# A change to a kernel

A Trainium2 kernel in raw Bass. Each change is traced through the code before it is run; then its result is given, and at the end why.

## The inputs

From the reference program:

~~~python
D_MODEL = 1024
BATCH = 1
SEQ = 256
DEPTH = 2
CHUNK = 64
BRANCH_W = 512
N_BRANCH = 3
EPS = 1e-6
SG_BLOCK = 128
SG_GROUPS = 4
SG_GROUP_W = BRANCH_W // SG_GROUPS
MLA_HEADS = 8
MLA_NOPE = 64
MLA_ROPE = 32
MLA_QK = MLA_NOPE + MLA_ROPE
MLA_V = 64
MLA_Q_RANK = 256
MLA_KV_RANK = 128
ROPE_THETA = 10000.0
Q_BLOCK = 128
GLA_HEADS = 4
GLA_DK = 64
GLA_DV = 128
GLA_GATE_RANK = 16
GLA_TAU = 16.0
SPLITS = (BRANCH_W, BRANCH_W, BRANCH_W,
          MLA_Q_RANK, MLA_KV_RANK, MLA_ROPE, MLA_HEADS * MLA_V,
          GLA_HEADS * GLA_DK, GLA_HEADS * GLA_DK, GLA_HEADS * GLA_DV,
          GLA_GATE_RANK, GLA_HEADS * GLA_DV,
          N_BRANCH * D_MODEL)
IN_COLS = sum(SPLITS)
DEPTH_2 = 1
HEAD_DIM = 64
GRID_W = 64
N_MEM = 256
NA_HEADS = 6
NA_WIN_ROWS = 8
NA_WIN_COLS = 16
ML_HEADS = 4
ML_CHUNK = 64
GDN_HEADS = 6
GDN_CHUNK = 64
CONV_K = 5
N_DIR = 2
XA_HEADS = 4
XA_HEAD_DIM = D_MODEL // XA_HEADS
D_FF = 4 * D_MODEL
NA_WIDTH = NA_HEADS * HEAD_DIM
def setup_inputs(seed=0):
    out = dict(first_inputs(seed))
    for name, value in second_inputs(seed + 1).items():
        if name != "x":
            out[name + "_2"] = value
    return out
def setup_inputs(seed=0):
    import zlib
    import numpy as np
    out = dict(_drawn_inputs(seed))
    spreads = {}
    factors = {'sg_ln_g': 8.0,
     'sg_ln_b': 8.0,
     'sg_b': 7.864,
     'mla_cq_g': 8.0,
     'mla_ckv_g': 8.0,
     'mla_q_g': 8.0,
     'mla_k_g': 8.0,
     'gla_o_g': 5.069,
     'norm_mix_w_2': 3.162,
     'na_rel_bias_2': 8.0,
     'ml_i_bias_2': 64.0,
     'ml_norm_w_2': 28.445,
     'gdn_norm_w_2': 8.0,
     'norm_xa_w_2': 8.0,
     'norm_mem_w_2': 8.0,
     'norm_ffn_w_2': 11.812,
     'norm_out_w_2': 8.13}
    for name, (base, spread) in spreads.items():
        noise = np.random.default_rng([zlib.crc32(name.encode()), seed]).standard_normal(out[name].shape)
        drawn = base * np.exp(spread * noise) if base else spread * noise
        out[name] = jnp.asarray(drawn.astype(out[name].dtype))
    for name, factor in factors.items():
        out[name] = (out[name] * factor).astype(out[name].dtype)
    return out
~~~

## The kernel

This version passes the check below. Parts that the changes do not touch are left out, as marked.

~~~python
from contextlib import ExitStack
import numpy as np
import concourse.bass as bass
from concourse import mybir
from concourse.alu_op_type import AluOpType as ALU
F32 = mybir.dt.float32
F32R = mybir.dt.float32r
I32 = mybir.dt.int32
I8 = mybir.dt.int8
ACT = mybir.ActivationFunctionType
X = mybir.AxisListType.X
P = 128
S = 256
T = S // P
D = 1024
KD = D // P
BANK = 512
EPS = 1e-6
# ... lines 19 to 23 left out
CH = 64
# ... lines 25 to 43 left out
NH, HD, GW = 6, 64, 64
MLH = 4
GNH = 6
# ... lines 47 to 63 left out
def bc(ap, pos, n):
    dims = [list(d) for d in ap.ap]
    dims.insert(pos, [0, n])
    return bass.AP(tensor=ap.tensor, offset=ap.offset, ap=dims)
def build(nc, A, out):
    ctx = ExitStack()
    with ctx:
# ... lines 71 to 74 left out
        def ev(name):
            if name not in sems:
                sems[name] = ctx.enter_context(nc.semaphore(name))
            return sems[name]
        def told(ins, name):
            if isinstance(name, tuple):
                sem, value = name
            else:
                made[name] = made.get(name, 0) + 1
                sem, value = ev(name), made[name]
            ins.then_inc(sem, 1)
            return sem, value
        def done(eng, ins, name):
            eng.wait_ge(*told(ins, name))
        xT = sb("xT", [P, KD, S])
        xn = sb("xn", [P, T * D])
# ... lines 91 to 95 left out
        arena = sb("arena", [P, ARENA_W])
        arena_r = nc.alloc_sbuf_tensor_at("arena_r", [P, ARENA_W], F32R, offset=nc.sbuf_base - 4 * ARENA_W)
        tiny = sb("tiny", [P, 544])
        ident = sb("ident", [P, P])
# ... lines 100 to 102 left out
        sel = sb("sel", [MLH, MLH, CH])
        cols = sb("cols", [P, R_END])
        rin = sb("rin", [P, 32])
        rout = sb("rout", [P, 32])
        rtmp = sb("rtmp", [P, 32])
        ssq = sb("ssq", [P, 32])
# ... lines 109 to 119 left out
        own_eye = sb("own_eye", [P, CH])
        band = sb("band", [P, GW])
        psum = ctx.enter_context(nc.psum_tensor("psum", [P, 8, BANK], F32))
        def at(where, off, *shape):
            n = int(np.prod(shape))
            ap = where[:, off:off + n]
            if len(shape) == 1:
                return ap
            names = "abcde"[:len(shape)]
            return ap.rearrange("p (%s) -> p %s" % (" ".join(names), " ".join(names)),
                                **dict(zip(names[1:], shape[1:])))
# ... lines 131 to 187 left out
        gd_kbT = at(arena, 1536, T, 2, 3, P)
        gd_x = at(arena, 1536, T, 2, 2, GNH // 2, CH)
        gd_u = at(arena, 1536, T, 2, GNH, HD)
        gd_kb = at(arena, 3072, T, 2, GNH, HD)
        gd_inv = at(arena, 4608, T, 2, GNH, CH)
# ... lines 193 to 199 stand in the diff
        gd_st = at(arena, 7680, 4, 2, 3, HD)
        gd_ks = at(arena, 9216, T, 2, GNH, HD)
        gd_kbe = proj2[:, :, 0:768].rearrange("p t (d h n) -> p t d h n", d=2, h=GNH)
        gd_vb = proj2[:, :, C_MLQ:C_MLQ + 768].rearrange("p t (d h n) -> p t d h n", d=2, h=GNH)
        gd_vn = at(arena, 15744, T, 2, GNH, HD)
        mem_sq = at(arena, 9216, D)
# ... lines 206 to 209 left out
        ml_row = at(arena, 12288, 2, 2, S)
        ml_max = at(arena, 13312, 3, 2, S)
        ml_n = at(arena, 12288, T, 2, MLH, HD + 1)
        ml_c = at(arena, 13328, 2, 4, 2, HD + 1)
        ml_T = at(arena, 14848, 4, S)
        ml_k = at(arena, 15872, T, 2, MLH, HD)
        ml_p = at(arena, 20352, T, 2, MLH, CH)
        ml_v = at(arena, 21376, T, MLH, HD + 1)
# ... lines 218 to 224 left out
        y2 = at(xn, 0, T, D)
# ... lines 226 to 231 left out
        ml_g = at(tiny, 256, T, 8)
        ml_m = at(tiny, 272, 2, 5)
# ... lines 234 to 243 left out
        mem = at(xn, 0, T, D)
        mem_diag = at(arena, 10240, T, P)
        xk_T = proj2[:, :, C_MLQ:C_MLQ + D]
        x_v = proj2[:, :, 0:D]
# ... lines 248 to 250 left out
        out_g = at(arena, 18432, D)
# ... lines 252 to 283 left out
        def copied(eng, *names):
            for b in sorted({where[n][0] for n in names}):
                eng.wait_ge(bank_free[b], max(where[n][1] for n in names if where[n][0] == b))
        def free(name):
            return bank_free[where[name][0]], where[name][1]
# ... lines 289 to 293 left out
        def w_cols(w, c0, n, more=False):
            rows_ = KD // CHUNKS
            for c in range(CHUNKS):
                src = w[c * rows_ * P:(c + 1) * rows_ * P, c0:c0 + n].rearrange("(k p) n -> p k n", p=P)
                if more:
                    i = len(chunks) - CHUNKS + c
                    parts, k, width = chunks[i]
                    chunks[i] = (parts + [(width, n, src)], k, width + n)
                else:
                    chunks.append(([(0, n, src)], rows_, n))
        def w_rows(w, r0):
            for c in range(CHUNKS):
                chunks.append(([(0, D, w[r0 + c * P:r0 + (c + 1) * P, :].rearrange("(k p) n -> p k n", p=P))], 1, D))
# ... lines 307 to 344 left out
        def _(pe):
# ... lines 346 to 378 left out
            def rms_row(i):
                def stage():
                    pe.wait_ge(ev("rx_ready"), i + 1)
                    b = open_bank(pe, ("rx_row", i))
                    for t in range(T):
                        m = mm(b[:, t * P:(t + 1) * P], rx[:, t:t + 1].to_broadcast([P, P]), ident[:, :], start=True, stop=True)
# ... lines 385 to 509 left out
            for l in range(DEPTH):
# ... lines 511 to 584 left out
                for t in range(T):
                    b = pv[t]
                    for pr in range(MH // 2):
                        for k in range(t + 1):
                            for z in range(2):
                                h = 2 * pr + z
                                src = pT[:, 0, h, :] if t == 0 else pT[:, 1 + h // 4, 2 * (h % 4) + k, :]
# ... lines 592 to 734 left out
            def decay_rows(t):
                def stage():
                    pe.wait_ge(ev("second_const"), 1)
# ... lines 738 to 755 left out
            def scaled_key_turns():
                pe.wait_ge(ev("gdkb_ready"), 1)
                for t in range(T):
                    for d in range(2):
                        flat = gd_kb[:, t, d, :, :].rearrange("p h n -> p (h n)")
# ... lines 761 to 788 left out
            def memory_turns(*gs):
                pe.wait_ge(ev("diag_ready"), 1)
# ... lines 791 to 859 left out
            def window_turns(t):
                pe.wait_ge(ev("nap_ready"), 6 * (t + 1))
                for q in range(3):
                    flat = na_s[t][:, :, :, :].rearrange("p z r n -> p (z r n)")
# ... lines 864 to 1093 left out
        def _(dve):
            V = nc.vector
            def v(ins, name="dve"):
                done(dve, ins, name)
            def vf(ins, name="dve"):
                told(ins, name)
            def rsqrt(n):
                r, y, z = rin[:, 0:n], rout[:, 0:n], rtmp[:, 0:n]
                v(V.tensor_scalar(y.bitcast(I32), r.bitcast(I32), 1, None, ALU.arith_shift_right))
                v(V.tensor_scalar(y.bitcast(I32), y.bitcast(I32), -1.0, float(RSQRT_GUESS), ALU.mult, ALU.add))
                for _ in range(3):
                    v(V.tensor_tensor(z, y, y, ALU.mult))
                    v(V.scalar_tensor_tensor(out=z, in0=z, scalar=-0.5, in1=r, op0=ALU.mult, op1=ALU.mult))
                    v(V.scalar_tensor_tensor(out=y, in0=z, scalar=1.5, in1=y, op0=ALU.add, op1=ALU.mult))
            lo_next = [0]
            def weights_lo(n):
                for _ in range(n):
# ... lines 1111 to 1113 left out
                    V.tensor_tensor(chunk_view(ring_lo, RAW, c), chunk_view(ring, RAW, c), plain(chunk_view(ring_hi, RING_HI, c)),
                                    ALU.subtract).then_inc(ev("wlo_ready"), 1)
# ... lines 1116 to 1151 left out
            def low(name, b, dst_lo, dst_hi, scale):
                hi_seen[0] += 1
                dve.wait_ge(ev("hi_made"), hi_seen[0])
                ins = V.scalar_tensor_tensor(out=dst_lo, in0=b, scalar=scale, in1=plain(dst_hi), op0=ALU.mult, op1=ALU.subtract)
# ... lines 1156 to 1172 left out
            for l in range(DEPTH):
# ... lines 1174 to 1307 left out
                vf(V.tensor_tensor(gl_la, gl_la, gl_b, ALU.subtract), "la_ready")
# ... lines 1309 to 1331 left out
                v(V.tensor_tensor(gl_b, b, gl_b, ALU.subtract), free(("gbl", l)))
# ... lines 1333 to 1345 left out
                for n in range(1, 3):
                    for pr in range(2):
                        c = 2 * (n - 1) + pr
                        c0 = (n % 2) * BANK + (n // 2) * 256 + pr * P
                        ins = V.scalar_tensor_tensor(out=gl_st[:, n, pr, :], in0=gl_st[:, n - 1, pr, :], scalar=gdec[:, c:c + 1],
# ... lines 1351 to 1354 left out
                for t in range(T):
                    n = ("gatt", l, t)
                    b = full(dve, n, 2)
                    for z in range(2):
                        ins = V.tensor_tensor(gl_att[:, t, 2 * z:2 * z + 2, :],
# ... lines 1360 to 1387 left out
                for t in range(T):
                    hi_seen[0] += 1
                    dve.wait_ge(ev("hi_made"), hi_seen[0])
                    vf(V.scalar_tensor_tensor(out=yT[:, 1, 1, :, t * P:(t + 1) * P], in0=y0T[:, :, t * P:(t + 1) * P], scalar=BRANCH_SCALE[0],
                                             in1=plain(yT[:, 1, 0, :, t * P:(t + 1) * P]), op0=ALU.mult, op1=ALU.subtract), "lo_made")
                dve.wait_ge(ev("glsq_ready"), l + 1)
                v(V.tensor_reduce(ssq[:, 0:8], at(arena, RC + 1024, 8, P), X, ALU.add))
                v(V.tensor_scalar(rin[:, 0:8], ssq[:, 0:8], 1.0 / GDV, EPS, ALU.mult, ALU.add))
                weights_lo(1)
                rsqrt(8)
                o3 = at(arena, RC, 8, P)
                v(V.tensor_tensor(o3, o3, bc(rout[:, 0:8], 2, P), ALU.mult))
# ... lines 1400 to 1407 left out
                def low_merged(q):
                    m = merged[:, 2 * q:2 * q + 2, :]
                    dve.wait_ge(ev("mhi_ready"), 4 * l + q + 1)
                    vf(V.scalar_tensor_tensor(out=hT[:, 1, 2 * q:2 * q + 2, :], in0=m, scalar=0.5, in1=plain(hT[:, 0, 2 * q:2 * q + 2, :]),
                                             op0=ALU.mult, op1=ALU.subtract), "mlo_ready")
# ... lines 1413 to 1459 left out
            def conv_taps(*columns):
# ... lines 1461 to 1463 left out
                for k in (0, 1, 3, 4):
                    o = k - 2
                    lo, hi = max(0, -o), S - max(0, o)
                    for j in columns:
# ... lines 1468 to 1470 left out
                        summed[j] = told(V.scalar_tensor_tensor(out=dst[:, lo:hi], in0=b[:, lo + o:hi + o], scalar=tap(k, j),
# ... lines 1472 to 1484 left out
            def decay_logs():
                dve.wait_ge(ev("spln_ready"), 1)
                v(V.scalar_tensor_tensor(out=gd_g, in0=sp[:, :, 8:20], scalar=0.0, in1=spl[:, :, 8:20], op0=ALU.max, op1=ALU.add))
                v(V.tensor_scalar(gd_g, gd_g, -1.0, None, ALU.mult))
                vf(V.tensor_tensor(gd_g, gd_g, bc(a_log, 1, T), ALU.mult))
                vf(V.scalar_tensor_tensor(out=sp[:, :, 0:8], in0=sp[:, :, 0:8], scalar=0.0, in1=spl[:, :, 0:8], op0=ALU.min,
# ... lines 1491 to 1502 stand in the diff
                for k in range(2):
                    c = 2 * g + k
                    vf(V.scalar_tensor_tensor(out=hT[:, 1, c, :], in0=b[:, k * S:(k + 1) * S], scalar=cols[:, R_MEM + c:R_MEM + c + 1],
                                             in1=plain(hT[:, 0, c, :]), op0=ALU.mult, op1=ALU.subtract), free(("memT", g)) if k else "dve")
            k4 = gd[:, :, 384:768].rearrange("p t (h n) -> p t h n", h=GNH)
# ... lines 1508 to 1515 stand in the diff
                g4 = gd[:, :, 0:768].rearrange("p t (h n) -> p t h n", h=12)
                v(V.tensor_tensor(g4, g4, bc(rout[:, 0:24].rearrange("p (t h) -> p t h", t=T), 3, HD), ALU.mult), "gdqk_ready")
                for d in range(2):
                    vf(V.tensor_tensor(gd_kb[:, :, d, :, :], k4, bc(beta[:, :, d * 6:d * 6 + 6], 3, HD), ALU.mult),
                      "gdkb_ready" if d else "dve")
# ... lines 1521 to 1535 stand in the diff
                        if d:
                            src = src[:, ::-1]
                        dst = ml_max[0:MLH, 1 + q, d, :].rearrange("p (a b) -> p a b", a=4)
                        vf(V.tensor_copy(dst, bc(src, 2, CH)), "mlm_ready" if (q, d) == (1, 1) else "dve")
            def decay_differences(t):
                for d in range(2):
# ... lines 1542 to 1550 stand in the diff
                v(V.tensor_tensor(gd_att[:, t, :, :, :], gd_att[:, t, :, :, :], bc(own[:, :, :], 2, GNH), ALU.mult))
            def by_parity(ap):
                return ap.rearrange("p (q z) n -> p z q n", z=2)
            def two_banks(name):
                return full(dve, name, 2).rearrange("p (z n) -> p z n", z=2)[:, :, 0:3 * CH].rearrange("p z (q n) -> p z q n", q=3)
            def key_products(t):
                for d in range(2):
                    a3 = by_parity(gd_a[:, t, d, :, :])
                    vf(V.tensor_tensor(a3, a3, two_banks(("kk", t, d)), ALU.mult), free(("kk", t, d)))
            def query_products(t):
                for d in range(2):
# ... lines 1562 to 1568 stand in the diff
            def inverse_level(k, t):
                if k < 5:
                    for z in range(2):
                        n = ("ty", k, t, z)
                        b = full(dve, n)[:, 0:GNH * CH].rearrange("p (e h n) -> p e h n", e=2, h=GNH // 2)
                        vf(V.copy_predicated(gd_invT[:, t, z, :, :, :], bc(level[:, :, k, :], 2, GNH // 2), b), free(n))
                for d in range(2):
                    n = ("tz", k, t, d)
                    b = full(dve, n)[:, 0:GNH * CH].rearrange("p (h n) -> p h n", h=GNH)
                    vf(V.copy_predicated(gd_inv[:, t, d, :, :], bc(level[:, d, k, :], 1, GNH), b), free(n))
            def mlstm_decays():
                for t in range(T):
# ... lines 1581 to 1589 stand in the diff
                                         op1=ALU.subtract))
                v(V.tensor_tensor(ml_e[:, 2, :, :], ml_bl, ml_col[:, 2, :, :], ALU.subtract))
                v(V.tensor_tensor(ml_e[:, 3, :, :], ml_e[:, 2, :, :], ml_col[:, 1, :, :], ALU.add))
                v(V.tensor_tensor(ml_e[:, 2, :, :], ml_e[:, 2, :, :], ml_g, ALU.add), "mlarg_ready")
            def mlstm_values():
                vf(V.tensor_copy(ml_v[:, :, :, 0:HD], proj2[:, :, C_MLV:C_MLV + 256].rearrange("p t (h n) -> p t h n", h=MLH)))
# ... lines 1596 to 1599 left out
            def mlstm_keys():
                dve.wait_ge(ev("mle_ready"), 1)
                for t in range(T):
                    for d in range(2):
                        k = proj2[:, t, C_MLK:C_MLK + 256].rearrange("p (h n) -> p h n", h=MLH)
# ... lines 1605 to 1607 left out
            def mlstm_scores():
                dve.wait_ge(ev("mlx_ready"), 1)
                for t in range(T):
                    p4 = ml_p[:, t, :, :, :]
                    v(V.tensor_tensor(p4, p4, bc(own[:, :, :], 2, MLH), ALU.mult))
                for t in range(T):
                    n = ("mqk", t)
                    b = full(dve, n, 2).rearrange("p (z n) -> p z n", z=2)[:, :, 0:2 * CH].rearrange("p z (r n) -> p z r n", r=2)
                    for d in range(2):
                        p4 = ml_p[:, t, d, :, :].rearrange("p (r z) n -> p z r n", z=2)
                        vf(V.tensor_tensor(p4, p4, b, ALU.mult), free(n) if d else "dve")
                vf(V.memset(ssq[:, 31:32], 0.0), "mlp_ready")
# ... lines 1620 to 1632 left out
            def head_norm(src, heads, c0, gate_, name):
                dst = y2[:, :, c0:c0 + heads * HD]
                d4 = dst.rearrange("p t (h n) -> p t h n", h=heads)
                for t in range(T):
                    v(V.tensor_tensor(d4[:, t, :, :], src[:, t, 0, :, 0:HD], src[:, t, 1, :, 0:HD], ALU.add))
                sq = src[:, :, 0, :, 0:HD]
                v(V.tensor_tensor(sq, d4, d4, ALU.mult))
                v(V.tensor_reduce(ssq[:, 0:T * heads].rearrange("p (t h) -> p t h", t=T), sq, X, ALU.add))
                v(V.tensor_scalar(rin[:, 0:T * heads], ssq[:, 0:T * heads], 1.0 / HD, EPS, ALU.mult, ALU.add))
                rsqrt(T * heads)
                r = rout[:, 0:T * heads].rearrange("p (t h) -> p t h", t=T)
# ... lines 1644 to 1655 left out
            def mlstm_out():
# ... lines 1657 to 1662 left out
                head_norm(ml_n, MLH, 640 - 256, ot, "mlstm_mixed")
            def decay_arguments():
                vf(V.tensor_copy(gd_e[:, 0, :, :], gd_c))
                vf(V.tensor_tensor(gd_e[:, 1, :, :], gd_cl, gd_c, ALU.subtract))
                vf(V.tensor_copy(gd_e[:, 2, :, :], gd_cl), "gdarg_ready")
            def scaled_keys(d):
# ... lines 1669 to 1673 left out
                for t in range(T):
                    vf(V.scalar_tensor_tensor(out=gd_vb[:, t, d, :, :], in0=gd[:, t, 768:1152].rearrange("p (h n) -> p h n", h=GNH),
                                             scalar=0.5, in1=bc(beta[:, t, d * 6:d * 6 + 6], 2, HD), op0=ALU.mult, op1=ALU.mult),
                      "gdv_ready" if (t, d) == (1, 1) else "dve")
            def window_mask(t):
                if t == 0:
                    dve.wait_ge(ev("band_ready"), 2)
                dve.wait_ge(ev(f"bias_in{t}"), 16 * N_BIAS_DMA)
                a3 = na_raw[:, t, :, :].rearrange("p h (a b) -> p (h a) b", b=GW)
                vf(V.tensor_tensor(a3, a3, bc(band[:, :], 1, 4 * NH), ALU.min), "bias_ready")
# ... lines 1684 to 1698 left out
            def new_values(j, d):
# ... lines 1700 to 1702 left out
                if j:
# ... lines 1704 to 1707 left out
                    vf(V.tensor_tensor(dst.rearrange(by, z=2), u.rearrange(by, z=2), b, ALU.subtract), free(name))
# ... lines 1709 to 1768 left out
            lo_until(19)
            conv_taps(6, 7)
            gate_inputs()
            lo_until(20)
# ... lines 1773 to 1780 stand in the diff
            vf(V.tensor_tensor(ml_g, ml_if[:, :, 0:8], ml_b, ALU.subtract), "mlg_ready")
            decay_arguments()
            lo_until(25)
            key_norms()
            decay_differences(0)
            lo_until(28)
# ... lines 1787 to 1796 stand in the diff
            key_products(0)
            lo_until(33)
            key_products(1)
            lo_until(34)
            query_products(0)
# ... lines 1802 to 1809 left out
            running_maxima()
            inverse_level(1, 0)
            inverse_level(1, 1)
            memory_low(2)
            memory_low(3)
# ... lines 1815 to 1820 stand in the diff
            mlstm_keys()
            scaled_keys(0)
            lo_until(38)
            inverse_level(3, 0)
# ... lines 1825 to 1839 left out
            vf(V.tensor_tensor(z2, z2, bc(gd_w, 1, T), ALU.mult))
# ... lines 1841 to 1869 left out
            head_norm(gd_o, GNH, 640, z2, "mixed_ready")
# ... lines 1871 to 1887 left out
            def attention_maxima(t, g):
# ... lines 1889 to 1891 left out
                v(V.tensor_tensor(x_s[:, t, 2 * g:2 * g + 2, :], b, bc(smax[:, 0:2], 2, S), ALU.subtract), free(n))
# ... lines 1893 to 1923 left out
            for i in range(16):
                weights_lo(2)
                if i == 6:
                    for t in range(T):
                        for h in range(2):
                            c = t * D + h * BANK
                            vf(V.tensor_copy(xn[:, c:c + BANK], full(dve, ("xt", t, h))), free(("xt", t, h)))
                dve.wait_ge(ev("h1hi_ready"), i + 1)
                vf(V.tensor_tensor(h1T[:, 1, 2 * i:2 * i + 2, :], h1[:, i % 4, :, :], plain(h1T[:, 0, 2 * i:2 * i + 2, :]),
                                  ALU.subtract), "h1_ready")
            weights_lo(len(chunks) - lo_next[0])
            dve.wait_ge(ev("tail_in"), 16)
            for t in range(T):
                for h in range(2):
                    dst = xn[:, t * D + h * BANK:t * D + (h + 1) * BANK]
# ... lines 1939 to 1942 left out
                if t:
                    vf(V.tensor_tensor(final[:, t, 0, :], xn[:, t * D:t * D + BANK], out_g[:, 0:BANK], ALU.mult))
                dve.wait_ge(ev("final_ssq"), 2 * (t + 1))
                v(V.tensor_tensor(rin[:, 0:1], ssq[:, 2 * t:2 * t + 1], ssq[:, 2 * t + 1:2 * t + 2], ALU.add))
                v(V.tensor_scalar(rin[:, 0:1], rin[:, 0:1], 1.0 / D, EPS, ALU.mult, ALU.add))
                rsqrt(1)
                v(V.tensor_copy(rx[:, t:t + 1], rout[:, 0:1]), "final_rms")
                if t:
                    v(V.scalar_tensor_tensor(out=final[:, t, 1, :], in0=xn[:, t * D + BANK:(t + 1) * D], scalar=rx[:, t:t + 1],
                                             in1=out_g[:, BANK:D], op0=ALU.mult, op1=ALU.mult), "out_ready")
# ... lines 1953 to 1955 left out
        def _(act):
            AC = nc.scalar.activation
            def a(ins, name="act"):
                done(act, ins, name)
            def af(ins, name="act"):
                told(ins, name)
            def residual_hi(tag, g0, *gs, dst_r=hT):
                for g in gs:
                    copied(act, (*tag, g))
                    for k in (2 * g, 2 * g + 1):
                        af(AC(dst_r[:, 0, k, :], xT[:, k, :], ACT.Copy, scale=cols[:, g0 + k:g0 + k + 1]), "xhi_ready")
# ... lines 1967 to 1970 left out
            def weights_hi(n=CHUNKS):
                for _ in range(n):
# ... lines 1973 to 1977 left out
                    AC(chunk_view(ring_hi, RING_HI, c), chunk_view(ring, RAW, c), ACT.Copy).then_inc(ev("whi_ready"), 1)
            def memory_high(g):
                b = full(act, ("memT", g))
                for k in range(2):
                    c = 2 * g + k
                    af(AC(hT[:, 0, c, :], b[:, k * S:(k + 1) * S], ACT.Copy, scale=cols[:, R_MEM + c:R_MEM + c + 1]), "memhi_ready")
            def high(name, dst, shape, scale=1.0):
                b = full(act, name).rearrange("p (a b) -> p a b", a=shape)
                af(AC(dst, b, ACT.Copy, scale=scale), "hi_made")
            def copy_out(name, dst, n, shape=None, scale=1.0, func=ACT.Copy, rows_=P, banks=1):
# ... lines 1988 to 1990 left out
                af(AC(dst, b, func, scale=scale), free(name))
            act.dma_start(rows[R_NORM:R_MIX, :], A["norm_g"].rearrange("l (k p) -> (l k) p", p=P)).then_inc(ev("norm_in"), 16)
            for l in range(DEPTH):
                def p1(i):
                    c0, n, parts = SLOTS1[i]
                    n //= parts
                    for t in range(T):
                        for q in range(parts):
                            copy_out(("p1", l, i, t, q), proj[:, t, c0 + q * n:c0 + (q + 1) * n], n, scale=rx[:, t:t + 1])
                def gates(i):
                    for g in range(2):
                        copied(act, ("gate", l, i, g))
                        for c in (4 * i + 2 * g, 4 * i + 2 * g + 1):
                            o = 3 * KD * l + c
                            af(AC(gate[:, c, :], gate[:, c, :], ACT.Tanh, scale=0.5, bias=gate_b[:, o:o + 1]), "gate_ready")
# ... lines 2006 to 2025 left out
                for t in range(T):
                    a(AC(tmp[:, 0:128], proj[:, t, COL_CKV:COL_CKV + 128], ACT.Square, accum_out=ssq[:, 6 + t:7 + t]),
# ... lines 2028 to 2034 left out
                if l == 0:
                    act.wait_ge(ev("angle_ready"), 1)
                    af(AC(trig[:, 1, :, 0:HALF], ang, ACT.Sin, scale=-1.0))
# ... lines 2038 to 2042 left out
                af(AC(tmp[:, 0:2048], tmp[:, 0:2048], ACT.Tanh, scale=GELU_C), "uvtanh_ready")
# ... lines 2044 to 2046 left out
                af(AC(at(tmp, 2048, T, 512), proj[:, :, COL_Z:COL_Z + 512], ACT.Tanh, scale=0.5), "ztanh_ready")
                weights_hi(2)
                for t in range(T):
                    for h in range(2):
# ... lines 2051 to 2053 left out
                        a(AC(qk[:, t, MH + 4 * h:MH + 4 * h + 4, 0:NOPE], b[:, :, 0:NOPE], ACT.Copy))
                        af(AC(mv[:, t, h * 256:(h + 1) * 256].rearrange("p (h n) -> p h n", h=4), b[:, :, NOPE:2 * NOPE], ACT.Copy),
# ... lines 2056 to 2069 left out
                for t in range(T):
                    a(AC(glrT[0:32, t * P:(t + 1) * P], ones[0:32, :], ACT.Copy))
# ... lines 2072 to 2076 left out
                for j in range(3):
                    copy_out(("sc", l, j), sc[:, j, :], 1024, scale=MQK ** -0.5, banks=2)
# ... lines 2079 to 2081 left out
                for j in range(3):
                    act.wait_ge(ev("s_ready"), 3 * l + j + 1)
                    af(AC(sc[:, j, :], sc[:, j, :], ACT.Exp), "p_ready")
# ... lines 2085 to 2089 left out
                flat = xn[:, 1536:2048]
                a(AC(flat, b, ACT.Abs))
                a(AC(flat, flat, ACT.Exp, scale=-1.0))
                af(AC(flat, flat, ACT.Ln, bias=1.0), "gln_ready")
# ... lines 2094 to 2100 left out
                af(AC(at(tmp, 1024, T, 512), proj[:, :, COL_ZB:COL_ZB + 512], ACT.Tanh, scale=0.5))
                af(AC(at(tmp, 2048, T, 512), proj[:, :, COL_ZC:COL_ZC + 512], ACT.Tanh, scale=0.5), "zb_ready")
                weights_hi(1)
                copy_out(("gb", l), flat, BANK)
                copied(act, ("gb", l))
                af(AC(gl_e, gl_b, ACT.Exp, scale=1.0 / GTAU))
                a(AC(gl_e2, gl_b, ACT.Exp, scale=-1.0 / GTAU), "ge_ready")
                b = full(act, ("gdec", l), 2).rearrange("p (z n) -> p z n", z=2)[:, :, 0:2]
                af(AC(gdec[:, :].rearrange("p (z n) -> p z n", z=2), b, ACT.Exp, scale=1.0 / GTAU), free(("gdec", l)))
                copied(act, ("gbl", l))
                af(AC(gl_b, gl_b, ACT.Exp, scale=1.0 / GTAU), "gks_ready")
# ... lines 2112 to 2125 left out
                for t in range(T):
                    copied(act, ("pv", l, t))
                    a(AC(yT[:, 1, 0, :, t * P:(t + 1) * P], y0T[:, :, t * P:(t + 1) * P], ACT.Copy, scale=BRANCH_SCALE[0]), "hi_made")
# ... lines 2129 to 2140 left out
                for q in range(4):
                    act.wait_ge(ev("merged_ready"), 4 * l + q + 1)
                    af(AC(hT[:, 0, 2 * q:2 * q + 2, :], merged[:, 2 * q:2 * q + 2, :], ACT.Copy, scale=0.5), "mhi_ready")
                    weights_hi((0, 1, 1, 0)[q])
                weights_hi(4)
            def p2(i):
                for t in range(T):
                    for q in range(2):
                        c = SLOTS2T[i] + q * 260
                        copy_out(("p2", i, t, q), proj2[:, t, c:c + 260], 260, scale=rx[:, t:t + 1])
            def conv_centre(p):
                copied(act, ("cv", p // 2, p % 2))
                for j in range(3 * (p // 2) + 2 * (p % 2), 3 * (p // 2) + 2 + p % 2):
                    c = R_CONV + 18 + j
                    af(AC(conv[:, j, :], gd_th[:, j, :], ACT.Copy, scale=cols[:, c:c + 1]), "tap_ready")
            def conv_tanh(q):
                act.wait_ge(ev("conv_done"), 3 * q + 3)
                a(AC(gd_th[:, 3 * q:3 * q + 3, :], conv[:, 3 * q:3 * q + 3, :], ACT.Tanh, scale=0.5), "convtanh_ready")
# ... lines 2159 to 2171 left out
            a(AC(mem_sq, mem[:, 0, :], ACT.Square, accum_out=ssq[:, 26:27]), "ssq_ready")
            af(AC(mem_sq, mem[:, 1, :], ACT.Square, accum_out=ssq[:, 27:28]), "ssq_ready")
# ... lines 2174 to 2187 left out
            af(AC(at(arena, PC, 640), at(arena, PC, 640), ACT.Copy, scale=0.5), "w_ready")
            p2(0)
            copied(act, *[("p2", 0, t, q) for t in range(T) for q in range(2)])
            af(AC(beta, proj2[:, :, K_GDB:K_GDB + 12], ACT.Tanh, scale=0.5))
            af(AC(zt, proj2[:, :, K_GDZ:K_GDZ + 384], ACT.Tanh, scale=0.5), "zt_ready")
            conv_tanh(1)
            act.wait_ge(ev("sp_ready"), 1)
            af(AC(a_log, a_log, ACT.Exp))
            a(AC(spl, sp, ACT.Abs))
            hi_until(20)
            a(AC(spl, spl, ACT.Exp, scale=-1.0))
# ... lines 2199 to 2213 left out
            af(AC(ot, proj2[:, :, C_MLO:C_MLO + 256], ACT.Tanh, scale=0.5), "ot_ready")
            act.wait_ge(ev("gdarg_ready"), 1)
            e1 = gd_e[:, :, :, :].rearrange("p q t n -> p (q t n)")
            af(AC(e1, e1, ACT.Exp), "gde_ready")
            hi_until(27)
            p2(2)
            def turned_keys(t):
                for q in range(2):
                    copy_out(("gqT", t, q), gd_T[:, 3 * q:3 * q + 3, t * P:(t + 1) * P], 384, shape=3)
            def turned_scaled_keys(t):
# ... lines 2224 to 2232 stand in the diff
                af(AC(ml_T[:, 0:2, t * P:(t + 1) * P], b[:, 0:2, :], ACT.Copy))
                af(AC(ml_T[:, 2:4, t * P:(t + 1) * P], b[:, 2:4, :], ACT.Copy, scale=HD ** -0.5), free(n))
            hi_until(28)
            decays(0)
            hi_until(30)
            decays(1)
            turned_keys(0)
# ... lines 2240 to 2245 stand in the diff
            hi_until(36)
            copy_out("mlrow", ml_row[0:MLH, :, :, :].rearrange("p q d n -> p (q d n)"), 1024, rows_=MLH, banks=2)
            turned_memory_heads(0)
            turned_memory_heads(1)
            memory_high(0)
            memory_high(1)
# ... lines 2252 to 2259 left out
            def turned_window_heads(t):
                copy_out(("naT", t, 0), na_T[:, 0:3, t * P:(t + 1) * P], 384, shape=3, scale=HD ** -0.5)
                copy_out(("naT", t, 1), na_T[:, 3:6, t * P:(t + 1) * P], 384, shape=3)
            def window_exp(t, z):
                act.wait_ge(ev("nas_ready"), 2 * t + z + 1)
                b = full(act, ("nas", t, z), 2)
                for r in range(3):
                    i = 6 * t + 3 * z + r
                    a(AC(na_s[t][:, z, r, :], b[:, r * S:(r + 1) * S], ACT.Exp, bias=na_max[:, i:i + 1], accum_out=na_sum[:, i:i + 1]),
                      "nap_ready")
                AC(rtmp[:, 31:32], na_sum[:, 0:1], ACT.Copy).then_inc(free(("nas", t, z))[0], 1)
            def delta_factors(t):
                for d in range(2):
                    copy_out(("gu2", t, d), gd_u[:, t, d, :, :], 384, shape=6)
                for d in range(2):
                    n = ("gw", t, d)
                    b = full(act, n, 2).rearrange("p (r n) -> p r n", r=2)[:, :, 0:3 * CH].rearrange("p r (q n) -> p r q n", q=3)
                    af(AC(gd_wk[:, t, d, :, :].rearrange("p q (r n) -> p r q n", r=2), b, ACT.Copy), free(n))
# ... lines 2278 to 2287 left out
            def high_mixed(name, k0, k1):
                for t in range(T):
                    n = ("yT2", name, t)
                    b = full(act, n)[:, 0:(k1 - k0) * P].rearrange("p (a b) -> p a b", a=k1 - k0)
                    af(AC(y2T[:, 0, k0:k1, t * P:(t + 1) * P], b, ACT.Copy), "hi_made")
# ... lines 2293 to 2302 left out
            turned_window_heads(1)
            hi_until(37)
            inverse_level(2, 0)
            inverse_level(2, 1)
            act.wait_ge(ev("mlarg_ready"), 1)
# ... lines 2308 to 2314 stand in the diff
            copy_out("mldec", ml_dec[:, :, :, :].rearrange("p a b c -> p (a b c)"), 16)
            inverse_level(4, 0)
            inverse_level(4, 1)
            act.wait_ge(ev("gdv_ready"), 1)
            window_exp(0, 0)
# ... lines 2320 to 2357 left out
            for t in range(T):
# ... lines 2359 to 2361 left out
                af(AC(s1, s1, ACT.Exp, scale=rx_more[:, t:t + 1]), "xe_ready")
            hi_until(67)
            memory_v(1)
            for t in range(T):
                for g in range(2):
                    n = ("xpT", t, g)
                    b = full(act, n).rearrange("p (m h n) -> p m h n", m=2, h=2)
                    af(AC(x_pT[:, :, 2 * g:2 * g + 2, t * P:(t + 1) * P], b, ACT.Copy), free(n))
# ... lines 2370 to 2380 left out
            for i in range(8):
                weights_hi()
                for g in range(2):
# ... lines 2384 to 2390 left out
                    af(AC(h1T[:, 0, 2 * k:2 * k + 2, :], h1[:, k % 4, :, :], ACT.Copy), "h1hi_ready")
            for _ in range(7):
                weights_hi()
            for t in range(T):
                for h in range(2):
                    c = t * D + h * BANK
                    copied(act, ("f2", t, h))
                    a(AC(at(proj_all, 2048, BANK), xn[:, c:c + BANK], ACT.Square, accum_out=ssq[:, 2 * t + h:2 * t + h + 1]), "final_ssq")
                act.wait_ge(ev("final_rms"), t + 1)
                h = 1 - t
                a(AC(final[:, t, h, :], final[:, t, h, :], ACT.Copy, scale=rx[:, t:t + 1]), "half_ready")
                act.dma_start(out[0, t * P:(t + 1) * P, h * BANK:(h + 1) * BANK], final[:, t, h, :]).then_inc(ev("stored"), 16)
        @block.gpsimd
        def _(pool):
# ... lines 2405 to 2410 left out
            g(G.memset(ident[:, :], 0.0))
            g(G.affine_select(out=ident[:, :], in_=ident[:, :], compare_op=ALU.not_equal, fill=1.0, base=0,
# ... lines 2413 to 2416 left out
            def masks():
# ... lines 2418 to 2425 left out
                g(G.affine_select(out=sel[:, :, :], in_=sel[:, :, :], compare_op=ALU.not_equal, fill=1.0, base=0,
                                  pattern=[[-1, MLH], [0, CH]], channel_multiplier=1))
# ... lines 2428 to 2442 left out
            def layer_vectors(l):
                if l:
                    pool.wait_ge(ev("y2_ready"), l)
                for dst, src in ((sgw, A["sg_w"][l].rearrange("g i j -> i g j")),
# ... lines 2447 to 2455 left out
                    pool.dma_start(dst, src).then_inc(ev("layer_in"), 16)
            def second_vectors():
                pool.wait_ge(ev("y2_ready"), DEPTH)
                for dst, src in ((ml_w, across(A["ml_norm_w_2"][0], 256)), (gd_w, across(A["gdn_norm_w_2"][0], 384)),
                                 (if_b[:, 0:8], across(A["ml_i_bias_2"][0], 8)), (if_b[:, 8:16], across(A["ml_f_bias_2"][0], 8)),
                                 (dt_b, across(A["gdn_dt_bias_2"][0], 12)), (a_log, across(A["gdn_a_log_2"][0], 12))):
                    pool.dma_start(dst, src).then_inc(ev("second_in"), 16)
            def relative_bias(first, last):
                bias = A["na_rel_bias_2"]
                rows_n, cols_n = bias.shape[2], bias.shape[3]
                for n in range(first, last):
# ... lines 2467 to 2469 left out
                    src = bass.AP(tensor=bias.tensor, offset=bias.offset + off, ap=[[1, 64], [cols_n, 4], [1, GW]])
                    dst = na_raw[64 * rl:64 * rl + 64, t, h, :].rearrange("p (a b) -> p a b", a=4)
                    pool.dma_start(dst, src).then_inc(ev(f"bias_in{t}"), 16)
# ... lines 2473 to 2498 left out
            for r in (0, CH):
                q = slice(r, r + CH)
                g(G.tensor_copy(own_eye[q, :], ident[q, q]))
                for d in range(2):
                    g(G.tensor_copy(own[q, d, :], causal[q, d, q]))
                    g(G.tensor_tensor(nstrict[q, d, :], ident[q, q], causal[q, d, q], ALU.subtract))
            g(G.memset(first[:, :, :], 0.0))
            for r in range(2):
                g(G.memset(first[64 * r:64 * r + 1, r, :], 1.0), "second_const" if r else "pool")
            relative_bias(13, 24)
            pool.wait_ge(ev("mixed_ready"), 1)
            pool.dma_start(out_g, across(A["norm_out_w_2"], D)).then_inc(ev("tail_in"), 16)
        @block.sync
        def _(sp_):
            for t in range(T):
                sp_.dma_start(xn[:, t * D:(t + 1) * D], A["x"][0, t * P:(t + 1) * P, :]).then_inc(ev("x_in"), 16)
            for c, (parts, _, _) in enumerate(chunks):
# ... lines 2516 to 2530 left out
                for w0, w, src in parts:
                    sp_.dma_start(chunk_view(ring, RAW, c)[:, :, w0:w0 + w], src).then_inc(ev(f"raw_full{c % RAW}"), 16)
# ... lines 2533 to 2556 left out
~~~

## The check

Each version is built for the chip and then run in the instruction-level simulator with its race detector on. The run must end, and the outputs must be finite and agree with the reference within bounds. A version can fail by a data race, a semaphore race, a deadlock, NaN or inf, wrong values, a read of memory that it has not written, or a refusal by the build. The simulator fills memory that was never written with NaN and refuses most reads of bytes that still belong to an earlier tile.

## Change 1, to the kernel above

~~~diff
--- before.py
+++ after.py
@@ -193,7 +193,7 @@
         gd_invT = at(arena, 3072, T, 2, 2, GNH // 2, CH)
         gd_ao = at(xn, 0, T, D)[:, :, 0:GNH // 2 * 2 * CH].rearrange("p t (d h n) -> p t d h n", d=2, h=GNH // 2)
         gd_wk = at(arena, 3072, T, 2, 3, P)
-        zt = at(arena, 4608, T, 384)
+        zt = at(arena, 9216, T, 384)
         gd_o = at(arena, 4608, T, 2, GNH, HD)
         gd_att = at(arena, 6144, T, 2, GNH, CH)
         gd_a = at(arena, 7680, T, 2, GNH, CH)
@@ -1491,12 +1491,6 @@
                                          op1=ALU.subtract), "lfg_ready")
                 vf(V.tensor_scalar(beta, beta, 0.5, 0.5, ALU.mult, ALU.add))
             z2 = proj2[:, :, K_GDZ:K_GDZ + 384]
-            def memory_scales():
-                dve.wait_ge(ev("ssq_ready"), 2)
-                v(V.tensor_scalar(rin[:, 0:2], ssq[:, 26:28], 1.0 / D, EPS, ALU.mult, ALU.add))
-                rsqrt(2)
-                for t in range(T):
-                    vf(V.tensor_scalar(mem_diag[:, t, :], ident[:, :], rout[:, t:t + 1], None, ALU.mult), "diag_ready" if t else "dve")
             def memory_low(g):
                 b = full(dve, ("memT", g))
                 dve.wait_ge(ev("memhi_ready"), 2 * g + 2)
@@ -1508,8 +1502,12 @@
             def key_norms():
                 dve.wait_ge(ev("gdsq_ready"), 1)
                 v(V.tensor_reduce(ssq[:, 0:24], gd_sq, X, ALU.add))
-                v(V.tensor_scalar(rin[:, 0:24], ssq[:, 0:24], 4 * EPS, None, ALU.add))
-                rsqrt(24)
+                vf(V.tensor_scalar(rin[:, 0:24], ssq[:, 0:24], 4 * EPS, None, ALU.add))
+                dve.wait_ge(ev("ssq_ready"), 2)
+                v(V.tensor_scalar(rin[:, 24:26], ssq[:, 26:28], 1.0 / D, EPS, ALU.mult, ALU.add))
+                rsqrt(26)
+                for t in range(T):
+                    vf(V.tensor_scalar(mem_diag[:, t, :], ident[:, :], rout[:, 24 + t:25 + t], None, ALU.mult), "diag_ready" if t else "dve")
                 qr = rout[:, 0:24].rearrange("p (t q h) -> p t q h", t=T, q=2)[:, :, 0, :]
                 vf(V.tensor_scalar(qr, qr, HD ** -0.5, None, ALU.mult))
             def normed_keys():
@@ -1521,15 +1519,23 @@
             def running_maxima():
                 copied(dve, "mlrow")
                 v(V.memset(ml_m[0:MLH, :, :], 0.0))
+                step = {}
                 for j in range(4):
                     for d in range(2):
                         n = j if d == 0 else 3 - j
                         src, dst = ml_row[0:MLH, 0, d, n * CH:(n + 1) * CH], ml_max[0:MLH, 0, d, n * CH:(n + 1) * CH]
                         if d:
                             src, dst = src[:, ::-1], dst[:, ::-1]
-                        v(V.tensor_tensor_scan(dst, src, src, ml_m[0:MLH, d, j:j + 1], ALU.max, ALU.max))
+                        if d in step:
+                            dve.wait_ge(*step[d])
+                        step[d] = told(V.tensor_tensor_scan(dst, src, src, ml_m[0:MLH, d, j:j + 1], ALU.max, ALU.max), "dve")
+                    for d in range(2):
+                        n = j if d == 0 else 3 - j
                         e = n * CH + (0 if d else CH - 1)
-                        v(V.tensor_tensor(ml_m[0:MLH, d, j + 1:j + 2], ml_max[0:MLH, 0, d, e:e + 1], ml_row[0:MLH, 1, d, e:e + 1], ALU.add))
+                        dve.wait_ge(*step[d])
+                        step[d] = told(V.tensor_tensor(ml_m[0:MLH, d, j + 1:j + 2], ml_max[0:MLH, 0, d, e:e + 1],
+                                                       ml_row[0:MLH, 1, d, e:e + 1], ALU.add), "dve")
+                dve.wait_ge(*step[1])
                 for q in range(2):
                     for d in range(2):
                         src = ml_m[0:MLH, d, q:q + 4]
@@ -1542,9 +1548,7 @@
                     n = ("gl", t, d)
                     b = full(dve, n)[:, 0:GNH * CH].rearrange("p (h n) -> p h n", h=GNH)
                     c = gd_c[:, t, d * 6:d * 6 + 6]
-                    v(V.tensor_tensor(gd_att[:, t, d, :, :], b, bc(c, 2, CH), ALU.subtract), free(n))
-                flat = gd_att[:, t, :, :, :].rearrange("p d h n -> p (d h n)")
-                vf(V.tensor_scalar(flat, flat, 0.0, None, ALU.min), "gdd_ready")
+                    vf(V.tensor_tensor(gd_att[:, t, d, :, :], b, bc(c, 2, CH), ALU.subtract), free(n))
             def decay_masked(t):
                 dve.wait_ge(ev("gdx_ready"), t + 1)
                 v(V.tensor_tensor(gd_a[:, t, :, :, :], gd_att[:, t, :, :, :], bc(nstrict[:, :, :], 2, GNH), ALU.mult))
@@ -1562,7 +1566,7 @@
                     a3 = by_parity(gd_att[:, t, d, :, :])
                     vf(V.tensor_tensor(a3, a3, two_banks(("kq", t)), ALU.mult), free(("kq", t)) if d else "dve")
             def inverse_start(t):
-                v(V.tensor_copy(gd_inv[:, t, :, :, :].rearrange("p d h n -> p (d h) n"), bc(own_eye[:, :], 1, 2 * GNH)))
+                dve.wait_ge(ev("eye_ready"), t + 1)
                 for d in range(2):
                     vf(V.copy_predicated(gd_inv[:, t, d, :, :], bc(level[:, d, 0, :], 1, GNH), gd_a[:, t, d, :, :]),
                       "inv0_ready" if (t, d) == (1, 1) else "dve")
@@ -1581,9 +1585,7 @@
                     for d in range(2):
                         n = ("mrow", t, d)
                         b = full(dve, n)[:, 0:MLH * CH].rearrange("p (h n) -> p h n", h=MLH)
-                        v(V.tensor_tensor(ml_p[:, t, d, :, :], bc(ml_g[:, t, d * 4:d * 4 + 4], 2, CH), b, ALU.subtract), free(n))
-                flat = ml_p[:, :, :, :, :].rearrange("p t d h n -> p (t d h n)")
-                vf(V.tensor_scalar(flat, flat, 0.0, None, ALU.min), "mld_ready")
+                        vf(V.tensor_tensor(ml_p[:, t, d, :, :], bc(ml_g[:, t, d * 4:d * 4 + 4], 2, CH), b, ALU.subtract), free(n))
                 copied(dve, "mlcol")
                 vf(V.tensor_tensor(ml_e[:, 0, :, :], ml_col[:, 1, :, :], ml_col[:, 0, :, :], ALU.subtract))
                 vf(V.scalar_tensor_tensor(out=ml_e[:, 1, :, :], in0=ml_b, scalar=-1.0, in1=ml_col[:, 0, :, :], op0=ALU.mult,
@@ -1773,8 +1775,6 @@
             conv_taps(8)
             decay_logs()
             lo_until(22)
-            window_mask(0)
-            window_mask(1)
             conv_silu(2)
             copied(dve, "cum")
             lo_until(23)
@@ -1787,10 +1787,7 @@
             normed_keys()
             lo_until(29)
             decay_differences(1)
-            dve.wait_ge(ev("zt_ready"), 1)
-            vf(V.scalar_tensor_tensor(out=z2, in0=zt, scalar=1.0, in1=z2, op0=ALU.add, op1=ALU.mult), "dve")
             lo_until(30)
-            memory_scales()
             decay_masked(0)
             decay_masked(1)
             lo_until(31)
@@ -1815,6 +1812,10 @@
             mlstm_decays()
             copied(dve, *[("p2", i, t, q) for i in (1, 2) for t in range(T) for q in range(2)])
             mlstm_values()
+            dve.wait_ge(ev("zt_ready"), 1)
+            vf(V.scalar_tensor_tensor(out=z2, in0=zt, scalar=1.0, in1=z2, op0=ALU.add, op1=ALU.mult), "dve")
+            window_mask(0)
+            window_mask(1)
             lo_until(37)
             inverse_level(2, 0)
             inverse_level(2, 1)
@@ -2224,9 +2225,10 @@
                 for d in range(2):
                     copy_out(("gkT", t, d), gd_kbT[:, t, d, :, :], 384, shape=3)
             def decays(t):
-                act.wait_ge(ev("gdd_ready"), t + 1)
+                copied(act, ("gl", t, 0), ("gl", t, 1))
                 e1 = gd_att[:, t, :, :, :].rearrange("p d h n -> p (d h n)")
-                af(AC(e1, e1, ACT.Exp), "gdx_ready")
+                a(AC(e1, e1, ACT.Abs))
+                af(AC(e1, e1, ACT.Exp, scale=-1.0), "gdx_ready")
             def turned_memory_heads(t):
                 n = ("mlT", t)
                 b = full(act, n).rearrange("p (k n) -> p k n", k=4)
@@ -2240,6 +2242,9 @@
             turned_keys(1)
             turned_scaled_keys(0)
             turned_scaled_keys(1)
+            act.wait_ge(ev("second_const"), 1)
+            for t in range(T):
+                af(AC(gd_inv[:, t, :, :, :].rearrange("p d h n -> p (d h) n"), bc(own_eye[:, :], 1, 2 * GNH), ACT.Copy), "eye_ready")
             p2(3)
             hi_until(35)
             p2(4)
@@ -2308,7 +2313,9 @@
             e1 = ml_e[:, :, :, :].rearrange("p q t n -> p (q t n)")
             af(AC(e1, e1, ACT.Exp), "mle_ready")
             p1_ = ml_p[:, :, :, :, :].rearrange("p t d h n -> p (t d h n)")
-            af(AC(p1_, p1_, ACT.Exp), "mlx_ready")
+            copied(act, *[("mrow", t, d) for t in range(T) for d in range(2)])
+            a(AC(p1_, p1_, ACT.Abs))
+            af(AC(p1_, p1_, ACT.Exp, scale=-1.0), "mlx_ready")
             hi_until(38)
             inverse_level(3, 0)
             inverse_level(3, 1)
~~~

### Trace

1. Hunks in order.
   - `zt` moves from arena 4608 to 9216 (768 columns, 9216–9983).
   - `memory_scales` goes. `key_norms` takes over its work through `rin[:, 24:26]`, `rsqrt(26)` and `rout[:, 24:26]`, and writes `mem_diag` (10240–10495).
   - `running_maxima` interleaves its two directions, with explicit waits on "dve".
   - `decay_differences` changes `v` to `vf` and loses the min and `gdd_ready`.
   - `inverse_start` loses its own copy of the eye and waits on `eye_ready`.
   - `mlstm_decays` changes `v` to `vf` and loses the min and `mld_ready`.
   - In DVE order, `window_mask` and the `z2` product move after `mlstm_values`.
   - In ACT, `decays` and the `ml_p` exponentials become Abs then Exp with scale -1. ACT writes the eye into `gd_inv` after `second_const`.

2. `zt` at 9216. `mem_sq` covers 9216–10239 and is written by ACT before `zt`. `copied(act, ("p2", 0, ...))` stands between, and it waits on increments of later ACT copies. `gd_ks` covers 9216–10751; its writer is not printed. The `z2` read of `zt` now precedes `scaled_keys(0)`. `mem_diag` starts at 10240, beyond 9983. Printed views show no conflict; the hidden views cannot be checked.

3. `rin`, `rout`, `rtmp` and `ssq` are 32 wide; columns 0–25 are used by `rsqrt(26)`, while `ssq` 26–27 are only read. The first `vf` on `rin[:, 0:24]` is followed by `v` on `rin[:, 24:26]`, whose wait has a later count on the same in-order queue, so both are complete. ACT issues the two `ssq_ready` increments before `p2(0)`, and they do not depend on `key_norms`. This closes with no cycle seen.

4. The sign of Abs/Exp. Old: exp(min(x,0)); new: exp(-|x|). They agree for x ≤ 0. For x > 0 both lie in (0,1] and are finite, and `own` or `nstrict` multiplies the block afterwards. Inside the causal part, decay differences and value-minus-running-maximum are ≤ 0 apart from rounding, where both forms give about 1. Values hold.

5. ACT ordering of the new exponentials. `copied(act, ("gl", t, 0), ("gl", t, 1))` waits on `bank_free` at the values that `vf(..., free(n))` gives after the writes. `a(AC(e1, e1, ACT.Abs))` waits on itself before Exp. `mrow` is treated the same way. `decay_masked` waits `gdx_ready`. Closed.

6. `running_maxima`. At j=0 both scans use the waited `memset`. The add for d waits `step[d]`. At j=1 the scan for d waits the add that wrote `ml_m[..., 1]`. At j=3 the last adds occur, and `dve.wait_ge(*step[1])` covers d=0 too, since it came earlier on the same queue and counter. Each dependent pair has a wait. Closed.

7. The eye. ACT waits `second_const` ≥ 1, which the pool gives once, at r=1, after its `own_eye` copies. `gd_inv` is 4608–6143; the former `zt` has left. ACT gives `eye_ready` once per t and DVE waits t+1. `ACT.Copy` from a broadcast SBUF operand is ordinary. The write itself is ordered before `copy_predicated`.

8. What did the removed self-waits cover? `v` is `done`: it makes DVE wait for its own instruction. `vf` only increments. The Trainium skill's VectorE page says the DRAIN does not make a same-engine read-after-write safe, and that a semaphore is the remedy; it also measures one intervening DVE op as removing the stale read. A race detector judges ordering, so each dependency needs tracing. The kernel's own style matches: the chain in `rsqrt` is all `v`, and the new scans wait explicitly.

9. First dependency: `vf(V.tensor_scalar(qr, qr, HD ** -0.5, ...))` is the last line of `key_norms`, with no wait. Then come `decay_differences(0)`, `lo_until(28)` and `normed_keys()`, whose first instruction multiplies `g4` by `rout[:, 0:24]`. Before the change, `v(V.tensor_tensor(gd_att[...]), free(n))` waited on a later DVE instruction and thereby ordered `qr`. Now both d trips are `vf`.
   Could another wait serve? `full(dve, ("gl", 0, d))` waits for PE output, and nothing printed makes PE wait for the `qr` write before it. For `lo_until(28)`, ACT runs `hi_until(28)` before `decays(0)`, so `whi_ready` carries no DVE increment from `gl`. A ring-slot wait through PE might order it, but lines 1111–1113 and the PE order are left out. No printed wait closes it.

10. Second dependency: `key_products(t)` ends with `vf(V.tensor_tensor(a3, a3, two_banks(("kk", t, d)), ...), free(...))`, writing `gd_a`. `inverse_start(t)` uses `gd_a[:, t, d, :, :]` as data of `copy_predicated`. The old first line of `inverse_start` was `v(V.tensor_copy(gd_inv...))`, whose self-wait also proved the earlier `gd_a` write complete. Its replacement, `dve.wait_ge(ev("eye_ready"), t + 1)`, waits on ACT work placed after `turned_scaled_keys(1)`. That ACT work waits for key turns, not for `key_products`.
   For t=1, d=1, after the write come `lo_until(34)` and `query_products(0)`, which is `vf` throughout. Lines 1802–1809 are hidden. PE could order this by reusing a `kk` bank for `kq`, but the bank order is hidden. Nothing printed orders the read.

11. Other moved items. The `z2` write is `vf`, read at `V.tensor_tensor(z2, z2, bc(gd_w, ...))`. Between them stand levels 2 and 3 of the inverse: `inverse_level(3, 0)` waits PE products built on level 2, which DVE writes after `z2`, so that order exists through PE. `window_mask` now comes after `mlstm_decays`. Were PE to wait on `bias_ready` ahead of `mrow`, a cycle would arise; the PE order is not printed. On ACT, `window_exp(0, 0)` comes after inverse levels 1 to 4, which fits the later mask. `mlstm_decays` keeps `v` on the `ml_e` chain, and its `ml_p` writes are read only after ACT.

12. Weighing. Arithmetic, sizes and cross-engine handshakes hold where visible. Two same-engine read-after-writes on VectorE lost the self-wait that had ordered them: `qr` into `normed_keys`, and `gd_a` into `inverse_start`. The `qr` read comes first. Hidden PE bank or ring waits could restore either order, which leaves some room for a pass. The likelier outcome is an unordered access reported by the race detector.

Verdict before the run: it fails with a data race (chance of passing: 35 in 100).

### Result

The version failed with a data race.

~~~text
RaceCondition: Single-core race (core 0)
READ(rout) without proper synchronization with prior op WRITE(rout) which is DVE instruction #714, but this READ is only synchronized with DVE instructions through #711.
Prior Instruction I-10285 : DVE TensorScalarPtr out=[dt.float32@rout_set:[[32, 128], [12, 2], [1, 6]]] in=[dt.float32@rout_set:[[32, 128], [12, 2], [1, 6]], 0.125] op0=AluOpType.mult reverse0=False op1=AluOpType.bypass reverse1=False apply_transpose=False is_tensor_scalar_addr=False is_scalar_tensor_tensor=False is_tensor_tensor_scan=False negate_second_output=False  update:S[dve]++1
Current Instruction I-10296 : DVE TensorTensor out=[dt.float32@proj_set+5200:[[8032, 128], [1152, 2], [1, 768]]] in=[dt.float32@proj_set+5200:[[8032, 128], [1152, 2], [1, 768]], dt.float32@rout_set:[[32, 128], [1, 24], [0, 64]]] op=AluOpType.mult  update:S[gdqk_ready]++1
~~~

## Trying a fix

Step 9 found this fault: write #714 is the `qr` scaling by 0.125 in `key_norms`, and I-10296 is the `g4` product in `normed_keys`, synchronized only through #711. A self-wait at the write repairs it; step 10's `gd_a` write in `key_products` gets the same.

~~~diff
--- before.py
+++ after.py
@@ -1510,5 +1510,5 @@
                     vf(V.tensor_scalar(mem_diag[:, t, :], ident[:, :], rout[:, 24 + t:25 + t], None, ALU.mult), "diag_ready" if t else "dve")
                 qr = rout[:, 0:24].rearrange("p (t q h) -> p t q h", t=T, q=2)[:, :, 0, :]
-                vf(V.tensor_scalar(qr, qr, HD ** -0.5, None, ALU.mult))
+                v(V.tensor_scalar(qr, qr, HD ** -0.5, None, ALU.mult))
             def normed_keys():
                 g4 = gd[:, :, 0:768].rearrange("p t (h n) -> p t h n", h=12)
@@ -1561,5 +1561,5 @@
                 for d in range(2):
                     a3 = by_parity(gd_a[:, t, d, :, :])
-                    vf(V.tensor_tensor(a3, a3, two_banks(("kk", t, d)), ALU.mult), free(("kk", t, d)))
+                    v(V.tensor_tensor(a3, a3, two_banks(("kk", t, d)), ALU.mult), free(("kk", t, d)))
             def query_products(t):
                 for d in range(2):
~~~

Each `v` waits for its own increment, so `rout` is complete before `normed_keys` and `gd_a` before `inverse_start`. No increment is added or moved, so counts and bank releases stay as they were, and neither wait can close a cycle. What remains is what the first race may have hidden: the new place of `zt`, the early eye write into `gd_inv`, and the later `window_mask` against a PE order that is not printed. A pass is more likely than not. Chance of passing: 73 in 100.

The patched version passed the check.

The pass confirms that the wait on the `qr` write cures the reported fault, and the change stays whole; the patched version was not run on a chip. The `v` in `key_products` rests on left-out lines, since another wait may already order `gd_a`, and no run tested it alone. It gives up issuing ahead of each product's completion. A wait in `inverse_start` before `copy_predicated` would serve instead.

## Why change 1 failed

The deciding rule comes from the message: on VectorE a read needs an order proved by a wait or an explicit drain even after a write on the same engine. The same `vf` on `qr` stands in the passing kernel, where the self-waiting subtraction in `decay_differences` also covered it.

A chip would likely not be harmed. The Trainium skill's VectorE page says the DRAIN does not make a same-engine read-after-write safe, but in its measured cases one intervening Vector operation removed the stale read; here at least two subtractions intervene (not run).

The trace in hindsight. The forecast before the first run was right, and step 9 decided it. The result settles step 9's doubt whether a hidden ring or bank wait orders the pair: none did. Step 10's second pair, `key_products` into `inverse_start`, is not named by the message, and the run stopped earlier. The patched version adds a self-wait there together with the one on `qr`, so its pass does not show whether the failing version orders this pair, and step 10's question stays open. The pass shows that the moves of `zt`, `window_mask` and the eye, and the order of `z2` in step 11, raise no fault in the patched version, although the reasons given for them rest partly on left-out lines.

To carry over. When a change removes a self-waiting Vector instruction, or turns it into one that only increments, then, for the same-engine read-after-writes, list the earlier unwaited Vector writes that its wait also covered, and find another wait or an explicit drain before each of their readers.
